# A change to a kernel

A Trainium2 kernel in raw Bass. Each change is traced through the code before it is run; then its result is given, and at the end why.

## The inputs

From the reference program:

~~~python
D_MODEL = 1024
BATCH = 1
SEQ = 256
DEPTH = 1
N_HEADS_ATTN = 8
HEAD_DIM = 64
ATTN_WIDTH = N_HEADS_ATTN * HEAD_DIM
IDX_HEADS = 8
IDX_DIM = 32
TOPK_MAX = 256
Q_BLOCK = 128
CONV_WIDTH = D_MODEL - ATTN_WIDTH
CONV_GROUPS = 8
CONV_K = 3
MIX_WIDTH = ATTN_WIDTH + CONV_WIDTH
ROPE_THETA = 500000.0
ROPE_DIM = HEAD_DIM // 4
D_FF = ((-(-8 * D_MODEL // 3)) + 255) // 256 * 256
DEEPNORM_ALPHA = (2.0 * DEPTH) ** 0.25
DEEPNORM_BETA = (8.0 * DEPTH) ** -0.25
EPS = 1e-5
NEG_INF = -1e30
IN_SPLITS = (ATTN_WIDTH, HEAD_DIM, HEAD_DIM, IDX_HEADS * IDX_DIM, IDX_DIM, IDX_HEADS,
             CONV_WIDTH, CONV_WIDTH, CONV_WIDTH)
IN_COLS = sum(IN_SPLITS)
DEPTH_2 = 2
N_MIXERS = 4
N_PER_MIXER = tuple((DEPTH_2 - m + N_MIXERS - 1) // N_MIXERS for m in range(N_MIXERS))
PLE_DIM = 256
ROPE_THETA_2 = 10000.0
EPS_2 = 1e-6
D_FF_2 = (-((-8 * D_MODEL) // 3) + 255) // 256 * 256
GLA_HEADS = 4
GLA_DK = D_MODEL // 2
GLA_DV = D_MODEL
GLA_HK = GLA_DK // GLA_HEADS
def setup_inputs(seed=0):
    out = dict(first_inputs(seed))
    for name, value in second_inputs(seed + 1).items():
        if name != "x":
            out[name + "_2"] = value
    return out
def setup_inputs(seed=0):
    import zlib
    import numpy as np
    out = dict(_drawn_inputs(seed))
    spreads = {}
    factors = {'ple_norm_2': 5.684,
     'gla_b_gate_f_2': 8.0,
     'gla_b_gate_b_2': 8.0,
     'diff_g_q_2': 3.644,
     'diff_g_k_2': 3.703,
     'diff_lam_q1_2': 2.864,
     'diff_lam_k1_2': 5.567,
     'diff_lam_k2_2': 6.176,
     'diff_g_sub_2': 2.796}
    for name, (base, spread) in spreads.items():
        noise = np.random.default_rng([zlib.crc32(name.encode()), seed]).standard_normal(out[name].shape)
        drawn = base * np.exp(spread * noise) if base else spread * noise
        out[name] = jnp.asarray(drawn.astype(out[name].dtype))
    for name, factor in factors.items():
        out[name] = (out[name] * factor).astype(out[name].dtype)
    return out
~~~

## The kernel

This version passes the check below. Parts that the changes do not touch are left out, as marked.

~~~python
from contextlib import ExitStack
import numpy as np
import concourse.bass as bass
from concourse import mybir
F32 = mybir.dt.float32
F32R = mybir.dt.float32r
ALU = mybir.AluOpType
ACT = mybir.ActivationFunctionType
AX = mybir.AxisListType.X
P = 128
T = 256
D = 1024
KT = D // P
TT = T // P
F = 2816
FT = F // P
HD = 64
NH = 8
IH, ID = 8, 32
# ... lines 20 to 28 left out
SLAB = 4096
# ... lines 30 to 40 left out
    at, n = {}, 0
    for name, k in rows:
        at[name] = n
# ... lines 44 to 78 left out
class Phase:
    def __init__(self, name, n, cols, tiles, dmas, by="split", loop=False, ahead=True, ring=True,
                 slot=None):
        self.name, self.n, self.cols, self.tiles, self.dmas = name, n, cols, tiles, dmas
        self.by, self.split, self.loop, self.ahead, self.ring = by, by == "split", loop, ahead, ring
        self.slot = slot
def plan():
    ffn = lambda k: [Phase(f"gate_up{k}", FT // 2, SLAB, 4, 2, loop=True), Phase(f"down{k}", KT, F, 1, 2, loop=True)]
    ple = lambda k: [Phase(f"ple_proj{k}", 1, 2048, 8, 1), Phase(f"ple_gate{k}", 2, SLAB, 4, 1)]
    ada = lambda i: Phase(f"ada{i}", 1, SLAB, 0, 1, by="mod", ahead=False, ring=i < 2, slot=i % 2)
    direct = lambda name, slot: Phase(name, 1, SLAB, 4, 1, by="direct", ahead=False, slot=slot)
    phases = [
# ... lines 91 to 97 stand in the diff
        Phase("diff_q", 2, SLAB, 4, 1), Phase("diff_k", 2, SLAB, 4, 1), Phase("diff_v", 2, SLAB, 2, 1),
        Phase("out2", 2, SLAB, 4, 1), *ffn(2), *ple(2),
    ]
    slabs = []
    used = {"split": 0, "mod": 0, "direct": 0, "kv": 0, "pe": 0}
    tile = 0
    slot_dmas, last = [0, 0], [None, None]
    for ph in phases:
        ph.s0, ph.j0, ph.tile0, ph.used0 = len(slabs), used["split"] // 4, tile, used[ph.by]
        if ph.slot is None:
            ph.slot = 1 - slot
        ph.landed, ph.free = [], []
        for _ in range(ph.n):
            used[ph.by] += 4 if ph.by in ("split", "kv") else 1
            tile += ph.tiles
            if ph.by == "direct":
                used["direct"] = tile
            if ph.ring:
                slot = (ph.slot + _) % 2
                slot_dmas[slot] += ph.dmas
                ph.landed.append(16 * slot_dmas[slot])
                ph.free.append(last[slot])
                last[slot] = (ph.by, used[ph.by])
                slabs.append(last[slot])
    for n, ph in enumerate(phases):
        ph.next = next((q for q in phases[n + 1:] if q.split), None) if ph.ahead else None
    return phases
PHASES = plan()
PH = {ph.name: ph for ph in PHASES}
class At:
    def __init__(self, i, it=None, b=None):
        self.i, self.it, self.b = i, it, b
        self.parity = i % 2 if it is None else (1 + b) % 2
    def of(self, values):
        if self.it is None:
            return values[self.i]
        step = values[3 + self.b] - values[1 + self.b]
        return self.it * step + values[1 + self.b]
    def lin(self, base, per):
        return base + self.i * per if self.it is None else self.it * (2 * per) + (base + (1 + self.b) * per)
def rounds(eng, ph, body):
    pairs = (ph.n - 2) // 2 if ph.loop else 0
    if not pairs:
        for i in range(ph.n):
            body(At(i))
        return
    body(At(0))
    with eng.Fori(0, pairs) as it:
        for b in range(2):
            body(At(it * 2 + (1 + b), it, b))
    for i in range(1 + 2 * pairs, ph.n):
        body(At(i))
def wait(eng, sem, value):
    if not isinstance(value, int) or value > 0:
        eng.wait_ge(sem, value)
class Steps:
    def __init__(self, eng, own):
        self.eng, self.own, self.n = eng, own, {}
    def seen(self, sem, k=1):
        self.n[sem.name] = self.n.get(sem.name, 0) + k
    def next(self, sem, k=1):
        self.seen(sem, k)
        self.eng.wait_ge(sem, self.n[sem.name])
    def again(self, sem=None, less=0):
        sem = sem or self.own
        wait(self.eng, sem, self.n.get(sem.name, 0) - less)
    def did(self, ins, sem=None):
        sem = sem or self.own
        self.seen(sem)
        ins.then_inc(sem, 1)
    def link(self, ins, sem=None):
        self.did(ins, sem)
        self.again(sem)
class Banks:
# ... lines 172 to 176 left out
    def claim(self, b, sem):
        self.settle(b)
        self.n[sem.name] = self.n.get(sem.name, 0) + 1
        self.last[b.name] = (sem, self.n[sem.name])
        return self.n[sem.name]
    def skip(self, b, sem, total):
        self.n[sem.name] = max(self.n.get(sem.name, 0), total)
        self.last[b.name] = (sem, total)
def build(nc, a, out):
    ctx = ExitStack()
    with ctx:
# ... lines 188 to 199 left out
        raw = [sb(f"raw{i}", SLAB) for i in range(2)]
        whi = [sb(f"whi{i}", SLAB, F32R) for i in range(2)]
        wlo = [sb(f"wlo{i}", SLAB, F32R) for i in range(2)]
# ... lines 203 to 219 left out
        om = sb("om", KT * T)
# ... lines 221 to 230 left out
        late = sb("late", SLAB, at=place["whi0"])
        macc0 = [sb(f"macc{i}", 512, at=place["om"] + 512 * i) for i in range(4)]
# ... lines 233 to 277 left out
        G = [ctx.enter_context(nc.psum_tensor(f"gemm{i}", [P, 512], F32)) for i in range(4)]
# ... lines 279 to 281 left out
        landed = [sem("landed0"), sem("landed1")]
# ... lines 283 to 293 left out
        tile_done = sem("tile_done")
        dve_read = sem("dve_read")
# ... lines 296 to 298 left out
        om_ready, ohi_ready, olo_ready = sem("om_ready"), sem("ohi_ready"), sem("olo_ready")
# ... lines 300 to 310 left out
        mixed_ready, mod_done, mod_read = sem("mixed_ready"), sem("mod_done"), sem("mod_read")
# ... lines 312 to 338 left out
        def tl(buf, t, n=1, w=T):
            if isinstance(t, int):
                return buf[:, t * w:(t + n) * w]
            return buf[:, bass.ds(t * w, n * w)]
# ... lines 343 to 351 left out
        def sum_free(i):
            before = [j for j in MOD_ORDER[:MOD_ORDER.index(i)] if MOD_SUM.get(j) is MOD_SUM[i]]
# ... lines 354 to 357 left out
        def flat(slot, k, n):
            buf = raw[slot] if isinstance(slot, int) else slot
            return buf[:, 0:k * n].rearrange("p (k n) -> p k n", k=k)
        w_in, ada = a["w_in"][0], a["w_ada"][0]
        gla_in, diff_in = a["gla_w_in_2"][0], a["diff_w_in_2"][0]
        def columns(w, c0):
            return lambda i, slot: [(flat(slot, KT, 512), kmaj(w, c0, 512, i))]
# ... lines 365 to 369 left out
        def down(w):
            def srcs(i, slot):
                v, s, h = flat(slot, FT, P), kmaj(w, 0, P, i), FT // 2
                return [(v[:, 0:h, :], s[:, 0:h, :]), (v[:, h:FT, :], s[:, h:FT, :])]
            return srcs
        def kv_slab(i, slot):
            return [(flat(slot, KT, KV), kmaj(w_in, C_K, KV))]
        def ada_halves(n, slot):
            v, s = flat(slot, KT, 512), kmaj(ada, 512 * n, 512)
# ... lines 379 to 383 left out
        def z_slab(i, slot):
            v = flat(slot, KT, 48)
            return [(v[:, :, 0:32], kmaj(gla_in, 3072, 32)), (v[:, :, 32:48], kmaj(gla_in, 3088, 16))]
        sources = {
            **{f"ada{i}": columns(ada, 512 * i) for i in (0, 1, 6)},
            "in_q": columns(w_in, 0), "in_kv": kv_slab,
            "in_gc": columns(w_in, C_GC), "in_hc": columns(w_in, C_HC), "in_gb": columns(w_in, C_GB),
            "out0": columns(a["w_out"][0], 0),
            "gate_up0": gate_up(a["w_gate"][0], 0, a["w_up"][0], 0), "down0": down(a["w_down"][0]),
# ... lines 393 to 398 left out
        for k in (1, 2):
# ... lines 400 to 402 left out
            sources[f"ple_proj{k}"] = lambda i, slot, w_p=w_p: [(flat(slot, 2, D), kmaj(w_p, 0, D))]
# ... lines 404 to 409 left out
            return G[at.parity if ph.tiles == 1 else t], T
        def quarters(ph, t):
            early = {1: (4,), 2: (2, 2), 4: (2, 2, 0, 0), 8: (4,) + 7 * (0,)}
            each = early[ph.tiles]
            return range(sum(each[:t]), sum(each[:t + 1]))
        def follow(ph, at):
# ... lines 416 to 422 stand in the diff
        block = ctx.enter_context(nc.Block())
        @block.sync
        def _(sp):
            sp.dma_start(rows_c[0:KT, :], a["c"][0].rearrange("(r n) -> r n", n=P)).then_inc(c_in, 16)
            sp.dma_start(ident, a["shape_constants"][:, 0:P]).then_inc(c_in, 16)
            def load_part(n):
                wait(sp, part_used, n - 1)
# ... lines 430 to 435 left out
            def load_gates():
                sp.wait_ge(mod_done, 12)
                sp.dma_start(wgate[0:RANK, :], a["gla_w_gate_f_2"][0]).then_inc(gates_in, 16)
                sp.dma_start(wgate[32:32 + RANK, :], a["gla_w_gate_b_2"][0]).then_inc(gates_in, 16)
            parts = lambda *ns: [lambda n=n: load_part(n) for n in ns]
            def load_late():
                wait(sp, tile_done, PH["in_q"].tile0 + 4)
                for dst, src in sources["ada6"](0, late):
                    sp.dma_start(dst, src).then_inc(late_in, 16)
            behind = {("ada1", 0): [load_x], ("in_q", 0): [*parts(0, 1), load_const, *parts(2, 3)],
                      ("in_hc", 0): parts(4, 5), ("in_gb", 0): [*parts(6, 7), load_late, *parts(8, 9)],
                      ("out0", 0): parts(10, 11, 12, 13), ("gate_up0", 0): parts(14, 15),
                      ("gate_up0", 1): parts(16, 17, 18, 19), ("gate_up0", 2): parts(20, 21),
                      **{("gate_up0", i): parts(18 + i) for i in range(4, 10)}, ("gla_z", 0): [load_gates]}
            for ph in PHASES:
                if not ph.ring:
                    i = int(ph.name[3:]) - 2
                    if i > 1:
                        continue
                    for half, (dst, src) in enumerate(ada_halves(i + 2, early[i])):
                        sp.dma_start(dst, src).then_inc(early_in[i][half], 16)
                    continue
                def load(at, ph=ph):
                    slot = (ph.slot + at.parity) % 2
                    if ph.free[0 if at.it is not None else at.i] is not None:
                        by = {f[0] for f in (ph.free[1:] if at.it is not None else [ph.free[at.i]])}
                        assert len(by) == 1
                        done = reader_done[by.pop()]
                        sp.wait_ge(done, at.of([f[1] if f else 0 for f in ph.free]))
                    for dst, src in sources[ph.name](at.i, slot):
                        sp.dma_start(dst, src).then_inc(landed[slot], 16)
                    for more in behind.get((ph.name, at.i), ()) if at.it is None else ():
                        more()
                if ph.name == "gate_up0":
                    for i in range(ph.n):
                        load(At(i))
# ... lines 472 to 482 left out
        def _(pool):
# ... lines 484 to 501 left out
            def ffn(k):
                ph = PH[f"gate_up{k}"]
                n0 = FT * k
                def body(at):
                    for j in range(2):
                        n = at.lin(n0 + j, 2)
                        t = at.lin(j, 2)
                        wait(pool, silu_done, n + 1)
                        wait(pool, up_in, n + 1)
                        wait(pool, actlo_ready, n - 1)
                        pool.tensor_tensor(tl(prod, j), tl(sg, j), tl(ut, j), ALU.mult).then_inc(prod_done, 1)
                        if not (isinstance(t, int) and t == 0):
                            wait(pool, acthi_ready, n)
                            pool.tensor_tensor(tl(actlo, t - 1), tl(prod, 1 - j), tl(acthi, t - 1).bitcast(F32),
                                               ALU.subtract).then_inc(actlo_ready, 1)
                rounds(pool, ph, body)
                wait(pool, acthi_ready, n0 + FT)
                pool.tensor_tensor(tl(actlo, FT - 1), tl(prod, 1), tl(acthi, FT - 1).bitcast(F32),
                                   ALU.subtract).then_inc(actlo_ready, 1)
            SQ_BEFORE = {"gla_z": 4, "gate_up1": GH, "gate_up2": 4}
            def skip_squares(name):
                me.seen(sq_ready, SQ_BEFORE[name])
# ... lines 524 to 531 left out
            def add_square(m, a0, slots, parity, n=None):
                wait(pool, sq_added, m + a0)
# ... lines 534 to 540 left out
            def sum_squares_early(name):
                n, a0, ph = me.n.get(sq_ready.name, 0), me.n.get(sq_added.name, 0), PH[name]
# ... lines 543 to 548 left out
                me.seen(sq_ready, KT)
                me.seen(sq_added, KT - 1)
                me.seen(squares_summed)
            def ple(k):
                a0 = me.n.get(sq_added.name, 0)
                for t in range(KT if k == 1 else KT - 1):
# ... lines 555 to 560 left out
                    if k == 1:
                        for m in {KT - 1: (t - 2, t - 1, t)}.get(t, (t - 2,) if t >= 2 else ()):
                            me.next(sq_ready)
                            add_square(m, a0, gsq, m % 2)
                if k == 1:
                    me.seen(sq_added, KT - 1)
                    me.seen(squares_summed)
            ffn(0)
            pool.wait_ge(tile_done, PH["down0"].tile0)
# ... lines 570 to 603 left out
        def _(act):
# ... lines 605 to 622 left out
            def split(ph, at, q):
                slot, w = (ph.slot + at.parity) % 2, ph.cols // 4
                hslot = (ph.j0 + at.parity) % 2
                if q == 0:
                    act.wait_ge(landed[slot], at.of(ph.landed))
                act.activation(whi[hslot][:, q * w:(q + 1) * w], raw[slot][:, q * w:(q + 1) * w],
                               ACT.Copy).then_inc(hi_ready, 1)
            def ahead(ph, at, q):
# ... lines 631 to 633 left out
                if q == 0:
                    wait(act, tile_done, at.lin(ph.tile0, ph.tiles))
                split(*nxt, q)
            def high_and_square(m, o, a0, src, hi, slots, parity):
                wait(act, om_ready, m + (o + 1))
                act.activation(tl(hi, m), src, ACT.Copy).then_inc(ohi_ready, 1)
                wait(act, sq_added, m + (a0 - 1))
                act.activation(tl(slots, parity), tl(res, m), ACT.Square).then_inc(sq_ready, 1)
            def next_seen():
                for sem_ in (om_ready, ohi_ready, sq_ready):
                    me.seen(sem_, KT)
                me.seen(sq_added, KT - 1)
            def prep(order=range(KT), free=None, squares=False, then=None, hi=ohi):
                if free:
                    wait(act, tile_done, free)
                for t in order:
                    me.next(om_ready)
                    me.did(act.activation(tl(hi, t), tl(om, t), ACT.Copy), ohi_ready)
                    if then:
                        then(t)
                    if squares:
                        me.did(act.activation(tl(sq, t), tl(res, t), ACT.Square), sq_ready)
# ... lines 656 to 670 left out
            def group_root(groups, src, buf, scale, e, banks, then=None):
# ... lines 672 to 674 left out
                roots([(banks[n], tl(buf, 2 * g, 2)) for n, g in enumerate(groups)], scale, e)
# ... lines 676 to 678 left out
            for t in range(KT):
                me.did(act.activation(tl(om, t), tl(res, t), ACT.Identity, bias=mod[:, t:t + 1],
                                      scale=mod[:, 8 + t:9 + t]), om_ready)
            def tile_square(freed):
                def after(at, t, tiles):
                    m = at.lin(t, tiles)
                    wait(act, dve_read, m + (freed + 1))
                    act.activation(tl(ln_sq, m), tl(res, m), ACT.Square, scale=D ** -0.5).then_inc(ln_sq_ready, 1)
                return after
            def evac(dst_of, sem_, scale_of=None):
                def one(ph, at, t):
                    wait(act, tile_done, at.lin(ph.tile0 + t + 1, ph.tiles))
# ... lines 691 to 694 left out
            def gemm(name, one=None, after=None):
                ph = PH[name]
                def body(at):
                    for t in range(ph.tiles):
                        for q in quarters(ph, t):
                            ahead(ph, at, q)
                        if one:
                            one(ph, at, t)
                        if after:
                            after(at, t)
                rounds(act, ph, body)
            def split_all(name, free=None, qs=range(4)):
                if free:
                    wait(act, tile_done, PH[free].tile0 + 4)
                for q in qs:
                    split(PH[name], At(0), q)
            def take(name, t, dst, ready):
                wait(act, tile_done, PH[name].tile0 + t + 1)
# ... lines 713 to 719 left out
            split_all("in_q")
            me.again(om_ready)
            me.did(act.activation(res[:, :], res[:, :], ACT.Copy, scale=ALPHA), res_scaled)
            for n, (bank, dst) in enumerate(((G[0][:, 0:T], tl(rope_in, 4)), (G[1][0:40, 0:T], tl(rope_in, 7)[0:40, :]),
# ... lines 724 to 745 left out
            def exponentials(i):
                me.next(max_ready)
                for qt, (c0, n) in enumerate(((0, P), (P, 2 * P))):
# ... lines 749 to 755 left out
            def scale_probabilities(i):
                act.wait_ge(inverted, i + 1)
                for qt, (c0, n) in enumerate(((0, P), (P, 2 * P))):
                    ap = logit[:, 384 * (i % 2) + c0:384 * (i % 2) + c0 + n]
                    ins = act.activation(ap, ap, ACT.Copy, scale=rsum[:, 2 * (i % 2) + qt:2 * (i % 2) + qt + 1])
                me.did(ins, prob_ready)
            def take_pair(p):
                act.wait_ge(pv_done, 2 * p + 2)
# ... lines 764 to 771 stand in the diff
                    group_root(0, G[0])
                    group_squares(2, gated_ready, 2)
            exponentials(0)
            for i in range(NH):
                scale_probabilities(i)
                if i + 1 < NH:
# ... lines 778 to 780 left out
                if i >= 2:
                    act.wait_ge(pv_done, i - 1)
                me.did(act.activation(tl(prob_t, i % 2, w=384), X[1][:, 0:384], ACT.Copy), pt_ready)
                if i in (2, 4, 6):
                    take_pair(i // 2 - 1)
            take_pair(3)
# ... lines 787 to 799 stand in the diff
                me.next(mean_ready)
                me.did(act.activation(sq_sum[:, :], mean[:, :], ACT.Square), mean_squared)
                me.next(var_ready)
                me.link(act.activation(rstd[:, 0:T], rstd[:, 0:T], ACT.Ln))
                me.did(act.activation(rstd[:, 0:T], rstd[:, 0:T], ACT.Exp, scale=-0.5), sd_ready)
                wait(act, tile_done, PH["out0" if n == 0 else "down0"].tile0 + 8)
                g, b = (fold[:, 0:8], fold[:, 8:16]) if n == 0 else (fold[:, 32:40], fold[:, 40:48])
                for t in range(KT):
                    if t % 2 == 0:
                        me.next(normed)
                    me.did(act.activation(tl(ohi, t), tl(res, t), ACT.Identity, bias=b[:, t:t + 1], scale=g[:, t:t + 1]),
                           ohi_ready)
                    me.did(act.activation(tl(om, t), tl(res, t), ACT.Identity, bias=b[:, t:t + 1], scale=g[:, t:t + 1]),
                           om_ready)
# ... lines 814 to 821 left out
            def ffn(k):
                n0 = FT * k
                def high(n, t, j):
                    wait(act, prod_done, n + 1)
                    act.activation(tl(acthi, t), tl(prod, j), ACT.Copy).then_inc(acthi_ready, 1)
                def after(at, t):
                    if t % 2 == 0:
                        return
                    j = t // 2
                    n, m = at.lin(n0 + j, 2), at.lin(j, 2)
                    wait(act, gate_in, n + 1)
                    wait(act, prod_done, n - 1)
                    act.activation(tl(sg, j), tl(gt, j), ACT.Silu).then_inc(silu_done, 1)
                    if not (isinstance(m, int) and m == 0):
                        high(n - 1, m - 1, 1 - j)
                gemm(f"gate_up{k}", after=after)
                high(n0 + FT - 1, FT - 1, 1)
                log_exp()
                o, a0 = me.n.get(om_ready.name, 0), me.n.get(sq_added.name, 0)
                early = lambda at, t: high_and_square(at.i, o, a0, tl(om, at.i), ohi, dsq, at.parity)
                square0 = tile_square(FIRST_RES["down0"])
                gemm(f"down{k}", after=early if k else lambda at, t: square0(at, t, 1))
                if k:
                    next_seen()
            layer_norm(0, False)
            ffn(0)
            layer_norm(1, True)
            def out_gemm(name):
                o, a0 = me.n.get(om_ready.name, 0), me.n.get(sq_added.name, 0)
                gemm(name, after=lambda at, t: high_and_square(4 * at.i + t, o, a0, tl(om_next, t % 2), ohi, dsq, t % 2))
                next_seen()
            gemm("gla_q")
            root(X[0], T + 2, 1.0 / D, 1, rstd[:, :])
            gemm("gla_k")
# ... lines 856 to 864 left out
            ph = PH["gla_v"]
# ... lines 866 to 876 left out
            gemm("gla_v", v_evac, gla_after)
            gemm("gla_r")
# ... lines 879 to 882 left out
            for h in range(GH + 1):
# ... lines 884 to 886 left out
                if h == 0:
                    wait(act, tile_done, PH["gla_r"].tile0 + 8)
# ... lines 889 to 892 left out
            prep(hi=xhi, free=PH["gla_r"].tile0 + 8)
            out_gemm("out1")
            def ple(k):
                gemm(f"ple_proj{k}", evac(lambda at, t: tl(pp, t), pp_ready))
                root(X[0], T, 1.0 / D, 1, rstd[:, 0:T])
                def after(at, t):
                    n = KT * (k - 1) + 4 * at.i + t
                    act.wait_ge(ple_in, n + 1)
                    wait(act, ple_prod, n - 1)
                    act.activation(tl(sg, t % 2), tl(gt, t % 2), ACT.Sigmoid).then_inc(ple_sig, 1)
                    m = 4 * at.i + t
                    if early and m:
                        high_and_square(m - 1, o, a0, tl(om, m - 1), dhi, gsq, (m - 1) % 2)
                o, a0 = me.n.get(om_ready.name, 0), me.n.get(sq_added.name, 0)
                early = k == 1
                gemm(f"ple_gate{k}", after=after)
                if early:
                    high_and_square(KT - 1, o, a0, tl(om, KT - 1), dhi, gsq, 1)
                    next_seen()
            root(X[0], T, 1.0 / D, 1, rstd[:, 0:T])
            ffn(1)
# ... lines 914 to 916 left out
            for base, name in ((0, "diff_q"), (4, "diff_k")):
                def after(at, t, base=base):
# ... lines 919 to 930 left out
                gemm(name, after=after)
            gemm("diff_v", evac(v_dst(d_v), v_ready, v_scale))
# ... lines 933 to 965 left out
        def _(dve):
            me = Steps(dve, dve_step)
            def low(ph, at, q):
                slot, w = (ph.slot + at.parity) % 2, ph.cols // 4
                hslot = (ph.j0 + at.parity) % 2
                dve.wait_ge(hi_ready, at.lin(4 * ph.j0 + q + 1, 4))
                dve.tensor_tensor(wlo[hslot][:, q * w:(q + 1) * w], raw[slot][:, q * w:(q + 1) * w],
                                  whi[hslot][:, q * w:(q + 1) * w].bitcast(F32), ALU.subtract).then_inc(lo_ready, 1)
            def gemm(name, one=None, after=None, unroll=False):
                ph = PH[name]
                def body(at):
                    for t in range(ph.tiles):
                        nxt = follow(ph, at)
                        if nxt is not None:
                            for q in quarters(ph, t):
                                low(*nxt, q)
                        if one:
                            wait(dve, tile_done, at.lin(ph.tile0 + t + 1, ph.tiles))
                            one(at, t, bank_of(ph, at, t)[0])
                        if after:
                            after(at, t)
                if unroll:
                    for i in range(ph.n):
                        body(At(i))
                else:
                    rounds(dve, ph, body)
            def low_part(m, src, hi, lo):
                return dve.tensor_tensor(tl(lo, m), src, tl(hi, m).bitcast(F32), ALU.subtract)
            def prep(make, order=range(KT), free=None, hi=ohi, lo=olo):
                if free:
                    wait(dve, tile_done, free)
                def rest(t):
                    me.next(ohi_ready)
                    me.did(low_part(t, tl(om, t), hi, lo), olo_ready)
                last = None
                for t in order:
                    me.did(make(t), om_ready)
                    if last is not None:
                        rest(last)
                    last = t
                rest(last)
            def modulate(i):
                src = raw[PH[f"ada{i}"].slot] if i < 2 else early[i - 2]
                acc = macc0[i][:, :]
                for k in range(KT - 2):
                    if i < 2 and k == 0:
                        dve.wait_ge(landed[i], 16)
# ... lines 1013 to 1022 left out
            def modulate_part(n):
# ... lines 1024 to 1026 left out
                if part_ == 0:
                    wait(dve, mod_done, sum_free(i))
# ... lines 1029 to 1042 left out
            me.did(dve.tensor_copy(cols_a[:, :], G[0][:, 0:NA]), dve_read)
            modulate(2)
            modulate(3)
            dve.wait_ge(mod_done, 4)
            me.again(dve_read)
            me.link(dve.tensor_tensor(mod[:, 0:16], X[3][:, 0:16], A("b_ada", 0, 16), ALU.add), mod_read)
            me.did(dve.tensor_scalar(mod[:, 8:16], mod[:, 8:16], 1.0, None, ALU.add), mod_set)
            for t in range(KT):
                me.next(om_ready)
                me.link(dve.tensor_copy(tl(ohi, t), tl(om, t)), ohi_ready)
                me.did(dve.tensor_tensor(tl(olo, t), tl(om, t), tl(ohi, t).bitcast(F32), ALU.subtract), olo_ready)
            for q in range(4):
                low(PH["in_q"], At(0), q)
# ... lines 1056 to 1062 left out
            def rope_keys():
                me.next(rot_done)
                parts = ((4, slice(0, HD), 0, "sin_q"), (7, slice(0, ID), T, "sin_i"))
                for t, rows, c0, sin in parts:
# ... lines 1067 to 1070 left out
                for t, rows, _, _ in parts:
# ... lines 1072 to 1101 left out
            def short_conv(t):
                wait(dve, tile_done, PH["in_hc"].tile0 + t + 1)
# ... lines 1104 to 1106 left out
                me.link(dve.tensor_tensor(u[:, 2:T + 2], bank[:, 0:T], tl(gc, t), ALU.mult), dve_read)
# ... lines 1108 to 1127 left out
            def gated_conv(t):
                wait(dve, tile_done, PH["in_gb"].tile0 + t + 1)
                me.did(dve.tensor_tensor(tl(mixed, 4 + t), G[t][:, 0:T], tl(conv, t), ALU.mult), gated_ready)
            def group_make(src, buf, gain):
                def make(t):
                    if t % 2 == 0:
                        me.next(sd_ready)
                    return dve.scalar_tensor_tensor(tl(om, t), tl(src, t), gain(t), tl(buf, t), ALU.mult, ALU.mult)
                return make
            mix_make = group_make(mixed, mix_sq, lambda t: A("attn_norm_g", t) if t < 4 else A("conv_norm_g", t - 4))
# ... lines 1138 to 1154 left out
            for i in range(NH):
                invert_sums(i)
                if i + 1 < NH:
                    masked_maxima(i + 1)
                if i < 4:
                    short_conv(i)
# ... lines 1161 to 1173 stand in the diff
            me.link(dve.tensor_tensor(mod[:, 16:24], X[3][:, 16:24], A("b_ada", 16, 8), ALU.add), mod_read)
            me.next(lam_exp)
            me.link(dve.tensor_tensor(lam[:, 4:5], lam[:, 3:4], lam[:, 2:3], ALU.subtract))
            me.link(dve.tensor_scalar(lam[:, 4:5], lam[:, 4:5], -LAMBDA_INIT, None, ALU.add))
            me.did(dve.tensor_scalar(lam[:, 5:6], B("diff_g_sub_2"), 1.0 - LAMBDA_INIT, None, ALU.mult))
            def residual(tiles, gate=None):
                def one(at, t, bank):
# ... lines 1181 to 1186 left out
                    ins.then_inc(dve_read, 1)
                return one
            def add_to_residual(name, gate=None, after=None):
                gemm(name, residual(PH[name].tiles, gate), after)
                me.seen(dve_read, PH[name].tiles * PH[name].n)
            add_to_residual("out0", 16, lambda at, t: modulate_part(3 * PARTS + 4 * at.i + t))
            dve.wait_ge(mod_done, 10)
# ... lines 1194 to 1202 left out
            def layer_norm(n):
                me.again(dve_read)
# ... lines 1205 to 1212 left out
                def rest(t):
                    me.next(om_ready)
                    me.next(ohi_ready)
                    me.did(low_part(t, tl(om, t), ohi, olo), olo_ready)
# ... lines 1217 to 1223 left out
                wait(dve, tile_done, PH["out0" if n == 0 else "down0"].tile0 + 8)
# ... lines 1225 to 1239 left out
            def out_gemm(name, row):
                d, l = me.n.get(dve_read.name, 0), me.n.get(olo_ready.name, 0)
                def rest(m):
                    me.next(ohi_ready)
                    me.did(low_part(m, tl(om_next, m % 2), ohi, olo), olo_ready)
                def after(at, t):
                    m = 4 * at.i + t
                    dve.wait_ge(dve_read, d + m + 1)
                    wait(dve, olo_ready, l + m - 1)
                    me.did(dve.tensor_scalar(tl(om_next, m % 2), tl(res, m), B("norm_ffn_2", row + m), None, ALU.mult),
                           om_ready)
                    if m:
                        rest(m - 1)
                add_to_residual(name, None, after)
                rest(KT - 1)
            def ffn(k):
                n0 = FT * k
                def one(at, t, bank):
                    j = t // 2
                    n = at.lin(n0 + j, 2)
                    wait(dve, silu_done if t % 2 == 0 else prod_done, n - 1)
                    dst = tl(gt if t % 2 == 0 else ut, j)
                    if k == 0:
                        ins = dve.tensor_copy(dst, bank[:, 0:T])
                    else:
                        ins = dve.tensor_tensor(dst, bank[:, 0:T], rstd[:, 0:T], ALU.mult)
                    ins.then_inc(gate_in if t % 2 == 0 else up_in, 1)
                def part_beside(at, t):
                    if t == 3 and 1 <= at.i <= 2 * PARTS:
                        modulate_part(5 * PARTS + at.i - 1)
                gemm(f"gate_up{k}", one, None if k else part_beside, unroll=k == 0)
                if k == 0:
                    dve.wait_ge(mod_done, 12)
                    me.link(dve.tensor_tensor(mod[:, 40:48], X[3][:, 40:48], A("b_ada", 40, 8), ALU.add), mod_read)
                    dve.wait_ge(res_ready, KT)
                d, h = me.n.get(dve_read.name, 0), me.n.get(ohi_ready.name, 0)
                def early(at, t):
                    m = at.i
                    c = COL_B["ple_norm_2"] + KT * (k - 1)
                    gain = cols_b[:, c + m:c + m + 1] if isinstance(m, int) else cols_b[:, bass.ds(m + c, 1)]
                    dve.wait_ge(dve_read, at.lin(d + 1, 1))
                    dve.tensor_scalar(tl(om, m), tl(res, m), gain, None, ALU.mult).then_inc(om_ready, 1)
                    dve.wait_ge(ohi_ready, at.lin(h + 1, 1))
                    dve.tensor_tensor(tl(olo, m), tl(om, m), tl(ohi, m).bitcast(F32), ALU.subtract).then_inc(olo_ready, 1)
                def inputs(at, t):
                    if at.it is not None or at.i:
                        return
                    for layer in range(2):
                        me.next(p_trans)
                        me.link(dve.tensor_copy(tl(p_hi, layer, w=512), X[2 + layer][:, :]))
                        me.did(dve.tensor_tensor(tl(p_lo, layer, w=512), X[2 + layer][:, :],
                                                 tl(p_hi, layer, w=512).bitcast(F32), ALU.subtract), p_read)
                add_to_residual(f"down{k}", 40 if k == 0 else None, early if k else inputs)
                if k:
                    for sem_ in (om_ready, ohi_ready, olo_ready):
                        me.seen(sem_, KT)
            def ple(k):
                gemm(f"ple_proj{k}")
                root()
                def rest(t):
                    me.next(ohi_ready)
                    me.did(low_part(t, tl(om, t), dhi, xlo), olo_ready)
# ... lines 1302 to 1317 left out
                def one(at, t, bank):
                    m = 4 * at.i + t
                    wait(dve, ple_sig, KT * (k - 1) + m - 1)
# ... lines 1321 to 1345 left out
            for t in range(4):
                wait(dve, tile_done, PH["gla_q"].tile0 + t + 1)
# ... lines 1348 to 1440 left out
            for base, name in ((0, "diff_q"), (4, "diff_k")):
                def after(at, t, base=base):
# ... lines 1443 to 1488 left out
        def _(pe):
# ... lines 1490 to 1500 left out
            def gemm(name, freed, shape="plain", olo_from=None, order=range(KT), after=None, before=None,
# ... lines 1502 to 1504 left out
                def body(at):
# ... lines 1506 to 1511 left out
                    for t in range(ph.tiles):
                        bank, n = bank_of(ph, at, t)
                        if shape == "gate_up":
                            by = gate_in if t % 2 == 0 else up_in
                            if first:
                                banks.claim(bank, by)
                            else:
                                wait(pe, by, at.lin(FT * int(name[-1]) + t // 2 - 1, 2))
                        elif shape == "down" and not first:
                            wait(pe, freed, at.lin(base - 1, 1))
# ... lines 1522 to 1531 left out
                        for n_, k in enumerate(ks):
                            if first and t == 0 and olo_from is not None:
                                pe.wait_ge(olo_ready, olo_from + n_ + 1)
# ... lines 1535 to 1543 left out
                        ins.then_inc(tile_done, 1)
# ... lines 1545 to 1583 left out
            def modulation(i):
                if i < 4:
                    pe.wait_ge(landed[i] if i < 2 else early_in[i - 2][1], 16)
# ... lines 1587 to 1593 left out
                ins.then_inc(mod_done, 1)
# ... lines 1595 to 1618 left out
            w = flat(ph.slot, KT, KV)
            pe.wait_ge(landed[ph.slot], ph.landed[0])
            for k in range(KT):
                pe.wait_ge(om_ready, k + 1)
                for bank, (c0, c1) in zip(G, (K_V, KI_WI, QI_A, QI_B)):
                    if k == 0:
                        banks.claim(bank, rope_src)
                    ins = pe.matmul(bank[0:c1 - c0, 0:T], w[:, k, c0:c1], tl(om, k), start=k == 0, stop=k == KT - 1)
# ... lines 1627 to 1629 left out
            banks.claim(X[1], rot_read)
# ... lines 1631 to 1636 left out
            banks.claim(X[0], v_src)
# ... lines 1638 to 1644 left out
            def rotate(src, bank, mat, t):
                banks.claim(bank, rot_read)
# ... lines 1647 to 1649 left out
            def projection(name, t, freed):
                ph = PH[name]
                if not ph.split:
                    if t == 0:
                        pe.wait_ge(landed[ph.slot], ph.landed[0])
                    w = flat(ph.slot, KT, 512)
                    banks.claim(G[t], freed)
                    for k in range(KT):
                        ins = pe.matmul(G[t][:, 0:T], w[:, k, t * P:(t + 1) * P], tl(om, k), start=k == 0, stop=k == KT - 1)
                    ins.then_inc(tile_done, 1)
# ... lines 1660 to 1663 left out
                banks.claim(G[t], freed)
# ... lines 1665 to 1667 left out
                ins.then_inc(tile_done, 1)
            def index_scores(heads):
                for h in heads:
                    bank = X[h % 3]
                    banks.claim(bank, relu_done)
# ... lines 1673 to 1690 left out
            banks.claim(X[3], mod_read)
            modulation(4)
            def scores(i):
                banks.claim(X[0], score_read)
# ... lines 1695 to 1699 left out
            def turned(i):
                banks.claim(X[1], pt_ready)
# ... lines 1702 to 1706 left out
            def values(h):
                pt = tl(prob_t, h % 2, w=384)
                if h % 2 == 0:
                    banks.claim(X[2], attn_ready)
# ... lines 1711 to 1717 left out
            for i in range(NH):
                if i + 1 < NH:
                    scores(i + 1)
                if i < 4:
                    projection("in_hc", i, dve_read)
                else:
                    projection("in_gb", i - 4, gated_ready)
# ... lines 1725 to 1739 left out
            columns_by_c(6, late, range(2, KT), 0, KT - 1).then_inc(mod_done, 1)
            def next_operand():
                OPERANDS[0] += KT
                return OPERANDS[0]
            def mean_sums(tiles):
                for t in tiles:
                    if t == 0:
                        banks.claim(X[0], mean_ready)
                        banks.claim(X[1], var_ready)
                    pe.wait_ge(dve_read, STREAM[0] + t + 1)
                    pe.matmul(X[0][:, 0:T], ones[:, :], tl(res, t), start=(t == 0), stop=(t == KT - 1))
                    me.next(ln_sq_ready)
                    ins = pe.matmul(X[1][:, 0:T], ones[:, :], tl(ln_sq, t), start=(t == 0), stop=(t == KT - 1))
                    if t == KT - 1:
# ... lines 1754 to 1760 stand in the diff
                m = 4 * at.i + t
                if m:
                    mean_sums([m - 1])
# ... lines 1764 to 1770 stand in the diff
                        stats()
                if k == 0:
                    banks.claim(X[3], mod_read)
                gemm(f"gate_up{k}", gate_in, shape="gate_up", olo_from=next_operand(), after=after)
                if k == 0:
                    modulation(10)
                    modulation(11)
                STREAM[0] = banks.n[dve_read.name]
                def before(at):
                    if k == 0 and at.it is None and at.i == KT - 1:
                        mean_sums(range(KT - 2))
                def between(at, t):
                    if k or at.it is not None:
                        return
                    if at.i == 0:
                        pe.wait_ge(p_in, 16)
                        for layer in range(2):
                            bank = X[2 + layer]
                            banks.claim(bank, p_read)
                            for k_ in range(2):
                                for tt in range(TT):
                                    o = layer * 512 + tt * 256 + k_ * P
                                    ins = pe.transpose(bank[:, k_ * T + tt * P:k_ * T + (tt + 1) * P], pin[:, o:o + P],
                                                       ident)
                            ins.then_inc(p_trans, 1)
                    if at.i == KT - 1:
                        mean_sums([KT - 2])
                gemm(f"down{k}", dve_read, shape="down", before=before, after=between)
            def ple(k):
                start = next_operand()
                gemm(f"ple_proj{k}", pp_ready, shape="ple")
                stats()
                gemm(f"ple_gate{k}", ple_in, olo_from=start)
            layer_norm()
            keep_warm(X[2], 5)
            ffn(0, False)
# ... lines 1807 to 1809 left out
            ph = PH["gla_z"]
            slot = ph.slot
            pe.wait_ge(landed[slot], ph.landed[0])
            banks.claim(X[1], z_ready)
            for k in range(KT):
                pe.wait_ge(olo_ready, start + k + 1)
                ins = pe.matmul(X[1][0:48, 0:T], raw[slot][:, 48 * k:48 * (k + 1)], tl(om, k),
                                start=(k == 0), stop=(k == KT - 1))
            ins.then_inc(z_done, 1)
            gemm("gla_q", dve_read, after=lambda at, t: stats(tok=True) if t == 2 else None)
# ... lines 1820 to 1822 left out
            for b in range(4):
                banks.claim(X[b], la_read)
# ... lines 1825 to 1830 left out
            gemm("gla_k", dve_read)
            gemm("gla_v", v_ready, shape="token")
            gemm("gla_r", r_ready)
# ... lines 1834 to 1836 left out
            def outputs(h):
                bank = X[2 + h % 2]
                banks.claim(bank, go_read)
# ... lines 1840 to 1858 left out
            for h in range(GH + 1):
                if h < GH:
                    banks.claim(G[0], gs_read)
# ... lines 1862 to 1867 left out
                    banks.claim(G[1], kt_ready)
# ... lines 1869 to 1875 left out
                if h < GH:
                    pe.wait_ge(kt_ready, h + 1)
                    for bank in (X[1], X[0], G[2], G[3]):
                        banks.claim(bank, u_read)
# ... lines 1880 to 1887 left out
            for h in range(GH):
                if h % 2 == 0:
                    banks.claim(G[h // 2], sd_ready)
# ... lines 1891 to 1898 left out
            gemm("out1", dve_read, olo_from=start, operand=(xhi, xlo))
            ffn(1, True)
            ple(1)
            def block_sums(r):
                banks.claim(X[r % 2], qk_sd)
# ... lines 1904 to 1911 left out
            for base, name in ((0, "diff_q"), (4, "diff_k")):
                def after(at, t, base=base):
# ... lines 1914 to 1991 left out
~~~

## The check

Each version is built for the chip and then run in the instruction-level simulator with its race detector on. The run must end, and the outputs must be finite and agree with the reference within bounds. A version can fail by a data race, a semaphore race, a deadlock, NaN or inf, wrong values, a read of memory that it has not written, or a refusal by the build. The simulator fills memory that was never written with NaN and refuses most reads of bytes that still belong to an earlier tile.

## Change 1, to the kernel above

~~~diff
--- before.py
+++ after.py
@@ -91,7 +91,7 @@
         ada(0), ada(1), ada(2), ada(3),
         Phase("in_kv", 1, 8 * KV, 0, 1, by="kv", ahead=False, slot=0),
         Phase("in_q", 1, SLAB, 4, 1, ahead=False, slot=1), direct("in_gc", 0), direct("in_hc", 1), direct("in_gb", 0), ada(6),
-        Phase("out0", 2, SLAB, 4, 1, slot=1), *ffn(0),
+        Phase("out0", 2, SLAB, 4, 1, by="direct", slot=1), *ffn(0),
         Phase("gla_z", 1, 8 * 3 * RANK, 0, 2, by="pe"), Phase("gla_q", 1, SLAB, 4, 1),
         Phase("gla_k", 1, SLAB, 4, 1), Phase("gla_v", 2, SLAB, 2, 1), Phase("gla_r", 2, SLAB, 4, 1),
         Phase("out1", 2, SLAB, 4, 1), *ffn(1), *ple(1),
@@ -416,7 +416,7 @@
             if at.it is not None:
                 return ph, At(at.i + 1, at.it, at.b + 1)
             if at.i + 1 < ph.n:
-                return ph, At(at.i + 1)
+                return (ph, At(at.i + 1)) if ph.split else None
             return (ph.next, At(0)) if ph.next else None
         FIRST_RES = {"out0": 5, "down0": 5 + KT}
         reader_done = {"split": lo_ready, "mod": mod_done, "kv": kv_done, "direct": tile_done, "pe": z_done}
@@ -764,8 +764,6 @@
                 me.did(act.activation(tl(mixed, p), X[2][:, 0:T], ACT.Copy), attn_ready)
             group_root = lambda g, bank: roots([(bank, tl(mix_sq, 2 * g, 2))], 1.0 / HD, 0)
             def beside_head(i):
-                if i in (4, 5):
-                    split_all("out0", None, range(2 * i - 8, 2 * i - 6))
                 if i == 6:
                     group_squares(0, attn_ready, 2)
                 if i == 7:
@@ -787,13 +785,8 @@
             group_squares(1, attn_ready, 4)
             group_squares(3, gated_ready, 4)
             group_root(2, G[1])
-            prep(order=(0, 1), free=PH["in_gb"].tile0 + 4)
             group_root(1, X[1])
-            prep(order=(4, 5))
             group_root(3, X[0])
-            prep(order=(2, 3))
-            prep(order=(6, 7))
-            wait(act, mod_done, 8)
             square0 = tile_square(FIRST_RES["out0"])
             gemm("out0", after=lambda at, t: square0(at, t, 4))
             def layer_norm(n, squares):
@@ -1161,13 +1154,10 @@
                     modulate_part(2 * PARTS + i)
                 else:
                     gated_conv(i - 4)
-                for q in {5: (0, 1), 6: (2, 3)}.get(i, ()):
-                    low(PH["out0"], At(0), q)
-            prep(mix_make, order=(0, 1), free=PH["in_gb"].tile0 + 4)
+            wait(dve, tile_done, PH["in_gb"].tile0 + 4)
             me.again(gated_ready)
-            prep(mix_make, order=(4, 5))
-            prep(mix_make, order=(2, 3))
-            prep(mix_make, order=(6, 7))
+            for t in (0, 1, 4, 5, 2, 3, 6, 7):
+                me.did(mix_make(t), om_ready)
             dve.wait_ge(mod_done, 8)
             dve.wait_ge(res_scaled, 1)
             me.seen(pv_done, NH)
@@ -1754,7 +1744,7 @@
                         ins.then_inc(mean_done, 1)
             def layer_norm():
                 mean_sums(range(KT - 1, KT))
-            OPERANDS = [8]
+            OPERANDS = [0]
             STREAM = [banks.n[dve_read.name]]
             banks.claim(X[3], mod_read)
             def beside_out0(at, t):
@@ -1764,7 +1754,19 @@
                 if m in (4, 7):
                     modulation({4: 8, 7: 9}[m])
             keep_warm(X[2], 2)
-            gemm("out0", dve_read, olo_from=8, order=(0, 1, 4, 5, 2, 3, 6, 7), after=beside_out0)
+            ph = PH["out0"]
+            for i in range(2):
+                slot = (ph.slot + i) % 2
+                w = flat(slot, KT, 512)
+                pe.wait_ge(landed[slot], ph.landed[i])
+                for t in range(4):
+                    banks.claim(G[t], dve_read)
+                    for n, k in enumerate((0, 1, 4, 5, 2, 3, 6, 7)):
+                        if i == t == 0:
+                            pe.wait_ge(om_ready, KT + n + 1)
+                        ins = pe.matmul(G[t][:, 0:T], w[:, k, t * P:(t + 1) * P], tl(om, k), start=n == 0, stop=n == KT - 1)
+                    ins.then_inc(tile_done, 1)
+                    beside_out0(At(i), t)
             def ffn(k, stat):
                 def after(at, t):
                     if stat and t == 0 and at.it is None and at.i == 0:
~~~

### Trace

1. Hunks in order.
 - `plan`: `out0` becomes `by="direct"`, so `split` is False. This alters `used`, `last[slot]`, the `free` values of `gate_up0`, and every later `j0`.
 - `follow`: a non-split phase returns None between its own slabs.
 - ACT `beside_head`: the splits of `out0` slab 0 go (raw, whi, `hi_ready`).
 - ACT before `out0`: four `prep` calls (`om_ready`, `ohi_ready`) and `wait(act, mod_done, 8)` go.
 - DVE head loop: the `low` calls of `out0` go. The `prep` calls become plain `mix_make` into `om`, with `om_ready`.
 - PE: `OPERANDS` starts at 0.
 - PE: `gemm("out0", ...)` becomes a direct loop over raw slots, G[0..3], `tile_done` and `beside_out0`.

2. Split counts. `in_q` leaves `used["split"]` at 4, so `gate_up0` has `j0` = 1 where it had 3. Parity is the same, so slab 0 still goes to whi1/wlo1. `low` waits `4 * ph.j0 + q + 1` = 5..8, and ACT has made 4 `hi_ready` for `in_q` before these. The counts agree.

3. Does `late` (at whi0) get overwritten too early? `out0` slab 1 no longer writes whi0. `gate_up0` slab 1 does, behind `wait(act, tile_done, at.lin(ph.tile0, ph.tiles))`, that is after all of `out0`. PE issues `columns_by_c(6, late, ...)` before `out0`, and the Trainium skill's TensorE page states that matmuls complete in program order. That closes it.

4. Operand order of the new PE loop. `om_ready` has 8 from ACT's modulated tiles; DVE then makes tiles 0,1,4,5,2,3,6,7. PE waits `KT + n + 1` = 9..16 with `k` in the same order, so each `om` tile is written before its read. The raw slots are `(1 + i) % 2` = 1, 0, and the `landed` values come from the same plan. Each output is 256 fp32 columns of a bank, and the operands have the form of `projection`. DVE overwrites `om` only after `tile_done` of `in_gb`. This holds.

5. `OPERANDS`: `next_operand()` now returns 8 before `gate_up0`. `olo_ready` by then has 8 from `in_q` and none from `out0`. That agrees.

6. Ring loads. In `plan`, a direct phase sets `used["direct"] = tile` per slab. `out0` slab 0 (slot 1) leaves `("direct", tile0 + 4)`, and slab 1 (slot 0) leaves `("direct", tile0 + 8)`. `gate_up0` has slot 1 for slab 0 and slot 0 for slab 1. So SP now waits `tile_done >= out0.tile0 + 4` before `gate_up0` slab 0, and `>= out0.tile0 + 8` before slab 1. Before the change both waits were on `lo_ready`, met by DVE's splits of `out0`, the second of them during its first slab.

7. What else stands behind those loads on SP? `behind` lists `("out0", 0): parts(10, 11, 12, 13)`, `("gate_up0", 0): parts(14, 15)`, `("gate_up0", 1): parts(16, 17, 18, 19)`. The closure `more()` runs only after the slab's own wait and DMA in `load`. Does anything need those parts before the tiles are done?

8. DVE in `out0`: `modulate_part(3 * PARTS + 4 * at.i + t)`. The head loop uses `2 * PARTS + i` for i = 0..3, `out0` uses eight from `3 * PARTS`, and `gate_up0` starts at `5 * PARTS`; so PARTS = 4. `out0` therefore consumes parts 12..15 in slab 0 and 16..19 in slab 1. Parts 22..27 at `gate_up0` 4..9 complete 28 = 7 x 4, which fits. The body of `modulate_part` is left out; it has to consume part n as loaded.

9. First trips by hand, slab 0.
 - PE t=0: tile 0 done, and `beside_out0` has m=0.
 - t=1: tile 1, then `mean_sums([0])`, which waits `dve_read` for residual tile 0. DVE supplies it before `modulate_part(12)`.
 - t=2: tile 2, then `mean_sums([1])`. DVE's residual 1 follows part 12, which is already loaded.
 - t=3: tile 3 is done, so `tile_done` = tile0 + 4. SP loads `gate_up0` slab 0 and parts 14 and 15.
 - DVE's `modulate_part(14)` and `(15)` proceed. `load_part(15)` needs only `part_used` 14, met by parts 0..13.
 The first new wait is met.

10. Slab 1, one operation at a time.
 - PE m=4: tile 4, `mean_sums([3])`, `modulation(8)` from parts 12..15. These are met.
 - DVE i=1, t=0: `low` on `gate_up0` slab 0, which has landed; residual 4 with its `dve_read`; then `modulate_part(16)`.
 - Part 16 is issued by SP only after `gate_up0` slab 1 passes `tile_done >= out0.tile0 + 8`.
 - PE m=5: tile 5, `mean_sums([4])`, met by residual 4.
 - PE m=6: tile 6, then `mean_sums([5])`, which waits `dve_read >= STREAM[0] + 6`, the increment of residual 5.
 Residual 5 stands after `modulate_part(16)` in DVE's program. Tile 7 stands after this wait in PE's program.

11. Could another increment open the loop? `STREAM[0]` is taken before `out0`. `FIRST_RES["out0"]` = 5 says that five `dve_read` precede it, and DVE makes one per residual tile, so residual 4 brings 10 and the wait is for 11. `tile_done` stands at tile0 + 7 and SP needs tile0 + 8. PE waits for DVE, DVE for SP's part 16, and SP for PE's tile 7. ACT cannot help: its `ln_sq` squares also wait for `dve_read`. The cycle does not depend on timing.

12. Remaining place: the removed ACT `prep` calls also took eight `me.next(om_ready)`, and no printed line gives ACT a `seen` for them. ACT's later counts on `om_ready`, such as `o` in `ffn(1)`, are then 8 low, and it could read `om` too early. That lies after `out0`, beyond the cycle.

13. Ranking: the low `om_ready` count of step 12 is a later fault. The SP-DVE-PE cycle in slab 1 of `out0` occurs on every schedule and is met first. The forecast is that the run stops there, with no engine able to advance.

Verdict before the run: it deadlocks (chance of passing: 3 in 100).

### Result

The version deadlocked.

~~~text
DeadlockException: Deadlock detected!
simulate(): machine quiescent with 48 timeline(s) still parked — deadlock:
  core 0 I-1420: parked on SemWait { wait: SyncWait { sync_type: semaphore, id: 129, ant_name: Some("dve_read"), wait_mode: sem_ge_imm, wait_value: Some(11), wait_reg: None }, receive_overhead_ns: 8 }
  core 0 I-223: parked on SemWait { wait: SyncWait { sync_type: semaphore, id: 128, ant_name: Some("tile_done"), wait_mode: sem_ge_imm, wait_value: Some(24), wait_reg: None }, receive_overhead_ns: 0 }
  core 0 I-3249: parked on SemWait { wait: SyncWait { sync_type: semaphore, id: 102, ant_name: Some("part_in0"), wait_mode: sem_ge_imm, wait_value: Some(144), wait_reg: None }, receive_overhead_ns: 7 }
[cut]
~~~

## Trying a fix

Steps 10 and 11 found it: PE is parked at `dve_read` 11, SP at `tile_done` 24 and DVE at `part_in0` 144, part 16's count. Parts 16 to 19 must precede that slab wait. Step 12's missing `om_ready` count needs `me.seen` too.

~~~diff
--- before.py
+++ after.py
@@ -445,6 +445,6 @@
             behind = {("ada1", 0): [load_x], ("in_q", 0): [*parts(0, 1), load_const, *parts(2, 3)],
                       ("in_hc", 0): parts(4, 5), ("in_gb", 0): [*parts(6, 7), load_late, *parts(8, 9)],
-                      ("out0", 0): parts(10, 11, 12, 13), ("gate_up0", 0): parts(14, 15),
-                      ("gate_up0", 1): parts(16, 17, 18, 19), ("gate_up0", 2): parts(20, 21),
+                      ("out0", 0): parts(10, 11, 12, 13), ("gate_up0", 0): parts(14, 15, 16, 17, 18, 19),
+                      ("gate_up0", 2): parts(20, 21),
                       **{("gate_up0", i): parts(18 + i) for i in range(4, 10)}, ("gla_z", 0): [load_gates]}
             for ph in PHASES:
@@ -788,4 +788,5 @@
             group_root(1, X[1])
             group_root(3, X[0])
+            me.seen(om_ready, KT)
             square0 = tile_square(FIRST_RES["out0"])
             gemm("out0", after=lambda at, t: square0(at, t, 4))
~~~

SP now reaches part 16 after tile 3 of `out0`. `load_part(19)` waits for `part_used` 18, which part 17 supplies beside tile 5, so nothing ahead of the slab 1 load needs tile 7. The `seen` restores ACT's count of 16 before `layer_norm`. The remaining risk is a buffer alias or count in left-out lines; the removed `mod_done` wait is covered, because ACT's squares follow DVE's residuals. Chance of passing: 83 in 100.

The patched version passed the check.

The passing run confirms that the cycle is gone; it was not run on a chip. It does not prove the `me.seen(om_ready, KT)` hunk alone.

The patch cures the fault. "Parts 16 to 19 must precede" is too strong: tile 7 needs residual 5, so only part 16 must. The slab 1 load now also waits for `part_used` 18. The message line with 11 names no engine: by the code PE and ACT's square of tile 5 both wait for 11. That part 17 supplies `part_used` 18 rests on left-out lines.

## Why change 1 failed

The rule comes from the code and the message: a prefetch must not wait behind a wait that needs it. In the passing kernel the same `behind` lines stood. `low` on `out0` slab 1, done during slab 0, brought `lo_ready` to 12 and released SP.

A chip would hang too: the Trainium skill's "Debugging Trainium Hangs" page names unsatisfiable semaphore waits as a cause (not run).

The trace in hindsight. The forecast was right. Steps 10 and 11 decided it, and both hold: the message fits their counts. Step 8 rested on the left-out body of `modulate_part`, step 3 partly on left-out lines of `ahead`, and step 11 took the start value 5 from `FIRST_RES`; the message fits that 5, but its 11 alone does not prove it, since ACT's wait takes it from `FIRST_RES` too. Step 12's second fault, ACT's `om_ready` count 8 low, stands in the failing version behind the deadlock and was not run alone. The patched version does not have it: it adds `me.seen(om_ready, KT)`.

To carry over. When a change moves a buffer's release to a later event, list every DMA queued behind that release on the same issuing engine, and check that none feeds work which must finish before the release.
